# A change to a kernel

A Trainium2 kernel in raw Bass. Each change is traced through the code before it is run; then its result is given, and at the end why.

## The inputs

From the reference program:

~~~python
D_MODEL = 1024
BATCH = 1
SEQ = 512
DEPTH = 1
N_HEADS = 8
HEAD_DIM = 64
ATTN_WIDTH = N_HEADS * HEAD_DIM
MOBA_BLOCK = 256
MOBA_TOPK = 3
Q_CHUNK = 128
POOL_WINDOWS = (2, 4, 8, 16)
N_POOL_GROUPS = len(POOL_WINDOWS)
POOL_WIDTH = D_MODEL // 2
POOL_GROUP_IN = POOL_WIDTH // N_POOL_GROUPS
POOL_GROUP_OUT = D_MODEL // N_POOL_GROUPS
N_BRANCHES = 2
IN_PROJ_WIDTH = 3 * ATTN_WIDTH + POOL_WIDTH + N_BRANCHES * D_MODEL
N_EXPERT_GROUPS = 4
EXPERTS_PER_GROUP = 8
N_EXPERTS = N_EXPERT_GROUPS * EXPERTS_PER_GROUP
TOP_K_INNER = 2
EXPERT_HIDDEN = 256
N_ADA = 6
EPS = 1e-6
kernel_name = "hybrid_moba_pool_hiermoe_adaln"
_drawn_inputs = setup_inputs
def setup_inputs(seed: int = 0) -> dict:
    key = jax.random.key(seed)
    ks = jax.random.split(key, 24)
    f32 = jnp.float32
    L, D = DEPTH, D_MODEL
    def nrm(k, shape, s):
        return jax.random.normal(k, shape, f32) * s
    return {
        "x": nrm(ks[0], (BATCH, SEQ, D), 1.0),
        "c": nrm(ks[1], (BATCH, D), 1.0),
        "w_ada": nrm(ks[2], (L, D, N_ADA * D), 0.5 * D ** -0.5),
        "b_ada": nrm(ks[3], (L, N_ADA * D), 0.01),
        "norm1": 1.0 + nrm(ks[4], (L, D), 0.05),
        "w_in": nrm(ks[5], (L, D, IN_PROJ_WIDTH), D ** -0.5),
        "q_norm": 1.0 + nrm(ks[6], (L, HEAD_DIM), 0.05),
        "k_norm": 1.0 + nrm(ks[7], (L, HEAD_DIM), 0.05),
        "w_attn_up": nrm(ks[8], (L, ATTN_WIDTH, D), ATTN_WIDTH ** -0.5),
        "w_pool": nrm(ks[9], (L, N_POOL_GROUPS, POOL_GROUP_IN, POOL_GROUP_OUT), POOL_GROUP_IN ** -0.5),
        "pool_scale": 1.0 + nrm(ks[10], (L, D), 0.1),
        "w_out": nrm(ks[11], (L, D, D), D ** -0.5),
        "norm2": 1.0 + nrm(ks[12], (L, D), 0.05),
        "w_router_g": nrm(ks[13], (L, D, N_EXPERT_GROUPS), D ** -0.5),
        "b_router_g": nrm(ks[14], (L, N_EXPERT_GROUPS), 0.01),
        "w_router_e": nrm(ks[15], (L, D, N_EXPERTS), D ** -0.5),
        "b_router_e": nrm(ks[16], (L, N_EXPERTS), 0.01),
        "w1": nrm(ks[17], (L, N_EXPERT_GROUPS, EXPERTS_PER_GROUP, D, EXPERT_HIDDEN), D ** -0.5),
        "w3": nrm(ks[18], (L, N_EXPERT_GROUPS, EXPERTS_PER_GROUP, D, EXPERT_HIDDEN), D ** -0.5),
        "w2": nrm(ks[19], (L, N_EXPERT_GROUPS, EXPERTS_PER_GROUP, EXPERT_HIDDEN, D), EXPERT_HIDDEN ** -0.5),
    }
def setup_inputs(seed=0):
    import zlib
    import numpy as np
    out = dict(_drawn_inputs(seed))
    spreads = {}
    factors = {'b_ada': 4.5,
     'norm1': 5.324,
     'q_norm': 8.0,
     'k_norm': 8.0,
     'pool_scale': 3.319,
     'norm2': 3.939,
     'b_router_g': 8.0,
     'b_router_e': 8.0}
    for name, (base, spread) in spreads.items():
        noise = np.random.default_rng([zlib.crc32(name.encode()), seed]).standard_normal(out[name].shape)
        drawn = base * np.exp(spread * noise) if base else spread * noise
        out[name] = __import__('jax').numpy.asarray(drawn.astype(out[name].dtype))
    for name, factor in factors.items():
        out[name] = (out[name] * factor).astype(out[name].dtype)
    return out
~~~

## The kernel

This version passes the check below. Parts that the changes do not touch are left out, as marked.

~~~python
from contextlib import ExitStack
# ... lines 2 to 7 stand in the diff
ACT = mybir.ActivationFunctionType
AX = mybir.AxisListType
P = 128
T, D = 512, 1024
TT, KT = T // P, D // P
HEADS, HD = 8, 64
AW = HEADS * HD
HP = AW // P
PW = D // 2
WINDOWS = (2, 4, 8, 16)
NG, EPG = 4, 8
E = NG * EPG
# ... lines 20 to 23 left out
MAXB = 2 * T // SLOTS
# ... lines 25 to 31 left out
def hybrid_trunk(nc, x, c, w_ada, b_ada, norm1, w_in, q_norm, k_norm, w_attn_up, w_pool, pool_scale, w_out,
# ... lines 33 to 41 left out
    w3_v = w3.rearrange("l g e (p k) f -> (l g e) p (k f)", k=KT)
    w2_v = w2.rearrange("l g e (p k) n -> (l g e) p (k n)", k=FT)
    xn2_d = nc.dram_tensor("xn2_scratch", (T, D), F32).ap()
    y_d = nc.dram_tensor("y_scratch", (2 * T, D), F32).ap()
    ctx = ExitStack()
    with ctx:
        def sb(name, shape, dt=F32):
            return ctx.enter_context(nc.sbuf_tensor(name, shape, dt))
        def sem(name):
# ... lines 51 to 60 stand in the diff
        acc = sb("acc", [P, 2, D])
        probs = sb("probs", [P, 2, 2, CH])
        ident = sb("ident", [P, P])
        ones = sb("ones", [P, P])
        identb = sb("identb", [P, P], BF16)
        maskb = sb("maskb", [P, P], BF16)
        lowb = sb("lowb", [P, P], BF16)
        onesb = sb("onesb", [P, P], BF16)
        fold = sb("fold", [P, SLOTS])
        wr = sb("wr", [P, KT, NG + E])
        br = sb("br", [1, NG + E])
        cols = sb("cols", [P, 12, KT])
# ... lines 73 to 76 left out
        cth = cols[:, 10, :]
# ... lines 78 to 80 left out
        ss = sb("ss", [P, 2, 2, 8])
        nhalf = sb("nhalf", [P, 8])
        tokc = sb("tokc", [P, TT, 2], BF16)
        gidx = sb("gidx", [P, PAIRS], I32)
        sidx = sb("sidx", [P, PAIRS], I32)
        slotv = sb("slotv", [P, PAIRS, 4])
        iotas = sb("iotas", [P, 128])
        xtab = sb("xtab", [P, MAXB + 1], I32)
        cw = sb("cw", [P, 2, TT])
# ... lines 90 to 95 stand in the diff
                n *= s
            v = base[:, start:start + n]
            names = "abcd"[:len(shape)]
            if len(shape) == 1:
                return v
            return v.rearrange(f"p ({' '.join(names)}) -> p {' '.join(names)}", **dict(zip(names[1:], shape[1:])))
        AR = arena[:, :]
        OU = late[:, 0:8192]
        MG = late[:, 8192:12288]
        mergedT = MG.rearrange("p (k t) -> p k t", k=KT)
        slot = [carve(AR, 0, 4096), OU[:, 0:4096], OU[:, 4096:8192], carve(AR, 4096, 4096)]
        qT = carve(AR, 8192, HP, T)
        kT = carve(AR, 10240, HP, T)
        vt = carve(AR, 12288, TT, AW)
        pT = carve(AR, 14336, 4, T)
        attnT = carve(AR, 16384, HP, T)
        sg = carve(AR, 18432, KT, T)
# ... lines 113 to 119 left out
        xn2 = hT[:, :, :].rearrange("p a b -> p (a b)").rearrange("p (t d) -> p t d", t=TT)
# ... lines 121 to 123 left out
        HT = hT[:, :, :].rearrange("p a b -> p (a b)")
# ... lines 125 to 159 left out
        em, eq1, maskf, rm = (work(TT, E) for _ in range(4))
        maskm, oh2b = (work(TT * E // 2).bitcast(BF16).rearrange("p (t e) -> p t e", t=TT) for _ in range(2))
        tok1, tokg = (work(PAIRS) for _ in range(2))
        work = worker(route[:, :], ROUTE)
        oh1, oh2, rk = (work(TT, E) for _ in range(3))
        cnt = work(E)
        nx = [work(E) for _ in range(3)]
        xsum = st[:, 0:2 * MAXB].rearrange("p (h b) -> p h b", h=2)
        posf = work(2, TT)
# ... lines 169 to 184 stand in the diff
        c_loaded = sem("c_loaded")
        c_silu = sem("c_silu")
        small_loaded = sem("small_loaded")
        late_loaded = sem("late_loaded")
        cact_ready = sem("cact_ready")
        silu_ready = sem("silu_ready")
        sidx_ready = sem("sidx_ready")
        g_bias_loaded = sem("g_bias_loaded")
        consts_ready = sem("consts_ready")
        pool_link = sem("pool_link")
        chain = sem("chain")
        x_sq = sem("x_sq")
        x_var = sem("x_var")
        x_rstd = sem("x_rstd")
        xn_ready = sem("xn_ready")
        xT_ready = sem("xT_ready")
        hT_dve = sem("hT_dve")
        hT_act = sem("hT_act")
        ada_used = sem("ada_used")
        ada_rows_done = sem("ada_rows_done")
# ... lines 205 to 210 stand in the diff
        qk_sq = sem("qk_sq")
        qk_var = sem("qk_var")
        qk_rstd = sem("qk_rstd")
        qkT_ready = sem("qkT_ready")
        qkT_drained = sem("qkT_drained")
        pooled = sem("pooled")
        scores_ready = sem("scores_ready")
        negmax_ready = sem("negmax_ready")
        probs_raw = sem("probs_raw")
# ... lines 220 to 295 left out
                step(n, 0)
            with eng.Fori(1, TURNS - 1) as turn:
                for j in range(RING):
                    step(HEAD + j, turn)
            if before_last:
                before_last()
            for n in range(E - RING, E):
                step(n, 0)
        def reached(n, turn, m):
# ... lines 305 to 316 stand in the diff
            else:
                eng.wait_ge(unit_drained_act, u - U_V + 1)
        @block.sync
        def _(sp):
            sp.dma_start(cols[:, C_, :], c.rearrange("b (p k) -> (b p) k", k=KT)).then_inc(c_loaded, 16)
            for n, k in enumerate(CHUNKS):
                if n == 1:
# ... lines 324 to 349 stand in the diff
                sp.dma_start(w13[s][:, 1].rearrange("p k f -> p (k f)"), w3_v[e]).then_inc(w13_loaded[s], 16)
            def load2(e, s):
                sp.dma_start(w2s[s].rearrange("p k n -> p (k n)"), w2_v[e]).then_inc(w2_loaded[s], 16)
            def load_pair(n, turn):
                e = n + turn * RING
                for j in range(2):
                    sp.wait_ge(ab_done, e + (j + 1 - RING))
                    load13(e + j, (n + j) % RING)
                sp.wait_ge(y_done, turn * (RING // 2) + (n // 2 + 1 - RING // 2))
                for j in range(2):
                    load2(e + j, (n + j) % RING)
            for e in range(RING):
                if e == 4:
                    sp.wait_ge(yo_done, 2 * TT)
                load13(e, e)
                if e == 5:
                    sp.wait_ge(idx_psum, 2)
# ... lines 367 to 369 left out
            with sp.Fori(1, TURNS) as turn:
                for j in range(0, RING, 2):
                    load_pair(HEAD + j, turn)
            def overflow(b):
                e = sp.value_load(xtab[0:1, bass.ds(b, 1)], min_val=0, max_val=E - 1)
                for src, dst in ((w1_v, w13[0][:, 0].rearrange("p k f -> p (k f)")),
                                 (w3_v, w13[0][:, 1].rearrange("p k f -> p (k f)")),
                                 (w2_v, w2s[0].rearrange("p k n -> p (k n)"))):
                    sp.dma_start(dst, src[bass.ds(e, 1)].rearrange("o p n -> (o p) n")).then_inc(x_loaded_w, 16)
                sp.wait_ge(x_y, b + 1)
                sp.sem_inc(x_turns, 1)
            sp.wait_ge(y_done, PAIRS)
            overflow_blocks(sp, overflow)
            for i in range(3):
                sp.wait_ge(y_stored[i], 16 * len(range(i, PAIRS, 3)))
            sp.wait_ge(overflow_done, 1)
            for t in range(TT):
                sp.dma_start(yg[:, t].rearrange("p j d -> p (j d)"),
                             y_d[2 * P * t:2 * P * (t + 1), :].rearrange("(p j) d -> p (j d)", j=2)
                             ).then_inc(yg_loaded[t], 16)
            for t in range(TT):
                sp.wait_ge(out_ready, t + 1)
                sp.dma_start(out_v[t], xs[:, t, :]).then_inc(out_stored, 16)
            sp.wait_ge(out_stored, 16 * TT)
        @block.tensor
# ... lines 395 to 401 stand in the diff
                                               xn[:, t, k:D:KT], ident[:, :])
# ... lines 403 to 411 stand in the diff
                m = P * (u % 4)
# ... lines 413 to 422 stand in the diff
                pe.wait_ge(unit_drained_dve, u + 1)
                if u >= 2:
                    pe.wait_ge(qkT_drained, u - 1)
                for j in range(HP):
                    last = nc.tensor.transpose(bank[:, 4 + u % 2, P * j:P * (j + 1)],
                                               qn[:, u % 2, P * j:P * (j + 1)], ident[:, :])
                last.then_inc(qkT_ready, 1)
            def scores(a):
                j, qt = a // TT, a % TT
# ... lines 432 to 436 left out
                for h in range(2):
                    r = slice(HD * h, HD * (h + 1))
                    mm(bank[:, 2 + h, 0:n], qT[r, j, P * qt:P * (qt + 1)], kT[r, j, 0:n], start=True, stop=True)
                for h in range(2):
                    last = mm(bank[:, 2 + h, P * qt:n], identb[:, :], maskb[:, :], start=False, stop=True,
# ... lines 442 to 453 left out
            def pv(a):
# ... lines 455 to 461 left out
                for kt in range(qt + 1):
                    for h in range(2):
                        last = mm(bank[HD * h:HD * (h + 1), 6, q], vt[:, kt, P * j + HD * h:P * j + HD * (h + 1)],
                                  PT[:, a % 2, h, kt, :], start=kt == 0, stop=kt == qt)
                last.then_inc(attn_ready, 1)
            def side(*k):
                n = side_no[k]
                b = side_bank(n)
                if n > FIRST_A + 1:
                    pe.wait_ge(side_drained, n - 1)
                elif n == FIRST_A + 1:
                    pe.wait_ge(attn_drained, STEPS)
                elif n > 0:
                    pe.wait_ge(side_drained, n)
                if k[0] in ("g1", "g2"):
                    pe.wait_ge(ada_used, 2 if k[0] == "g1" else 8)
                    last = mm(bank[:, b, :], ones[:, :], acc[:, k[0] == "g2", CH * k[1]:CH * (k[1] + 1)],
                              start=True, stop=True)
                elif k[0] == "B":
                    m = k[1]
                    pe.wait_ge(pooled, m // 2 + 1)
                    if m == 0:
                        pe.wait_ge(late_loaded, 16 * LATE)
                    last = mm(bank[:, b, :], pw[:, m // 2, P * (m % 2):P * (m % 2) + P], pT[:, m // 2, :],
                              start=True, stop=True)
                elif k[0] == "cols":
                    pe.wait_ge(ada_used, 6)
                    for v in range(2):
                        for kk in range(KT):
                            last = mm(bank[:, b, 8 * v + kk:8 * v + kk + 1], acc[:, v, kk:D:KT], ones[:, 0:1],
                                      start=True, stop=True)
                else:
                    m = k[1]
                    if m == 0:
# ... lines 496 to 502 stand in the diff
                last.then_inc(side_done, 1)
            def ada_rows(v, part_half):
                n = 2 * v + part_half
                pe.wait_ge(slot_loaded[n], 16)
                w = slot[n].rearrange("p (k n) -> p k n", k=4)
                for kk in range(4):
                    k = 4 * part_half + kk
                    for h in range(2):
                        r = 32 * (2 * v + h)
                        last = mm(bank[r:r + 1, 7, :], cols[:, C_, k:k + 1], w[:, kk, CH * h:CH * (h + 1)],
                                  start=k == 0, stop=k == KT - 1, tile_position=(0, r))
                last.then_inc(ada_rows_done, 1)
            def ada_columns(v):
                pe.wait_ge(ada_rows_out, 2 * v + 2)
                for h in range(2):
                    r = 32 * (2 * v + h)
                    for m in range(KT):
                        last = mm(bank[SLOTS * h:SLOTS * (h + 1), 6, 8 * v + m:8 * v + m + 1],
# ... lines 521 to 538 left out
            for u in range(UNITS):
                a = u - U_P
                if 0 <= a < STEPS:
                    scores(a)
                unit_half(u, 0)
                if 1 <= u <= 8:
                    qk_transposes(u - 1)
                if 0 <= a - 1 < STEPS:
                    prob_transposes(a - 1)
# ... lines 548 to 561 stand in the diff
                n = 2 * t + h
                if n >= 2:
# ... lines 564 to 570 stand in the diff
                last.then_inc(yo_done, 1)
            def h2_transposes(t):
                pe.wait_ge(xn2_ready, t + 1)
                if t >= 2:
                    pe.wait_ge(h2T_dve, t - 1)
                    pe.wait_ge(h2T_act, t - 1)
                for k in range(KT):
                    last = nc.tensor.transpose(bank[:, 2 + 2 * (t % 2) + k % 2, P * (k // 2):P * (k // 2 + 1)],
                                               xn2[:, t, k:D:KT], ident[:, :])
                last.then_inc(h2T_psum, 1)
            def router(t):
# ... lines 582 to 584 left out
                for k in range(KT):
                    mm(o, h2T[:, t % 2, k, :], wr[:, k, :], start=k == 0, stop=False)
                mm(o, ones[0:1, :], br[:, :], start=False, stop=True).then_inc(logits_ready, 1)
            pe.wait_ge(side_drained, len(SIDE))
# ... lines 589 to 599 left out
            for t in range(TT):
                for s in range(t):
                    mm(bank[:, 7, 32 * t:32 * (t + 1)], onesb[:, :], maskv[:, s, :], start=s == 0, stop=False)
                mm(bank[:, 7, 32 * t:32 * (t + 1)], lowb[:, :], maskv[:, t, :], start=t == 0, stop=True)
            for s in range(TT):
                last = mm(bank[:, 7, 128:160], onesb[:, :], maskv[:, s, :], start=s == 0, stop=s == TT - 1)
            last.then_inc(rank_ready, 1)
            def slot_sums(g):
                pe.wait_ge(place_ready, g + 1)
                for q in IDX_GROUPS[g]:
                    for c, rhs in ((0, tokc[:, :, :]), (2, oh2b[:, :, 2 * q:2 * q + 2])):
                        for t in range(TT):
                            e = 2 * (q - IDX_GROUPS[g][0])
                            lhs = place[g][t][:, e:e + 2, :].rearrange("p e s -> p (e s)")
                            last = mm(idx_bank(g)[:, 4 * q + c:4 * q + c + 2], lhs, rhs[:, t, :],
# ... lines 615 to 627 left out
            def gate_up(n, turn):
# ... lines 629 to 635 left out
                for k in range(KT):
                    r = slice(SLOTS * (k % 2), SLOTS * (k % 2 + 1))
                    last = mm(bank[r, 2 + n % 2, :].rearrange("p (w f) -> p w f", w=2),
# ... lines 639 to 641 left out
            def fold_halves(n, turn):
# ... lines 643 to 646 left out
                for w in range(2):
                    for ft in range(FT):
                        last = mm(bank[:, 4 + n % 2, SLOTS * (2 * w + ft):SLOTS * (2 * w + ft + 1)],
                                  absb[:, n % 2, F * w + ft:F * (w + 1):FT], fold[:, :], start=True, stop=True)
                last.then_inc(st_done, 1)
            def down(n, turn):
# ... lines 653 to 659 left out
                for ft in range(FT):
                    for h in range(2):
                        for x, s in enumerate(slots):
                            last = mm(bank[SLOTS * x:SLOTS * (x + 1), 6 + h, :], hid[:, x, ft, :],
# ... lines 664 to 680 left out
            def overflow(b):
                pe.wait_ge(x_place, b + 1)
                for n in range(2 * TT):
                    mm(bank[0:SLOTS, 0, 0:2], xplace[:, n, :], tokc[:, n % TT, :],
                       start=n == 0, stop=n == 2 * TT - 1)
                for n in range(TT, 2 * TT):
                    last = mm(bank[0:SLOTS, 0, 2:3], xplace[:, n, :], onesb[:, 0:1],
# ... lines 688 to 696 left out
                for k in range(KT):
                    r = slice(SLOTS * (k % 2), SLOTS * (k % 2 + 1))
                    last = mm(bank[r, 2, :].rearrange("p (w f) -> p w f", w=2), xgT[:, k, 0:SLOTS],
# ... lines 700 to 702 left out
                for w in range(2):
                    for ft in range(FT):
                        last = mm(bank[:, 4, SLOTS * (2 * w + ft):SLOTS * (2 * w + ft + 1)],
# ... lines 706 to 708 left out
                for ft in range(FT):
                    for h in range(2):
                        last = mm(bank[0:SLOTS, 6 + h, :], hid[:, 0, ft, :],
# ... lines 712 to 716 left out
        def _(act):
            sc = nc.scalar
            act.dma_start(cols[:, N1, :], norm1.rearrange("b (p k) -> (b p) k", k=KT)).then_inc(small_loaded, 16)
            act.dma_start(cols[:, N2, :], norm2.rearrange("b (p k) -> (b p) k", k=KT)).then_inc(small_loaded, 16)
            act.dma_start(cols[:, BA:BA + 6, :], bada_v).then_inc(small_loaded, 16)
# ... lines 722 to 726 left out
            sc.activation(cth, cols[:, C_, :], ACT.Tanh, scale=0.5).then_inc(cact_ready, 1)
            for t in range(TT):
                act.wait_ge(x_loaded[t], 16)
                sc.activation(xn[:, t, :], xs[:, t, :], ACT.Square, accum_out=st[:, t:t + 1]).then_inc(x_sq, 1)
            for k in range(1, KT, 2):
                act.wait_ge(ab1_ready, 1)
                act.wait_ge(xT_ready, 4 if k < 6 else 8)
                sc.activation(hT[:, k, :], bank[:, k, :], ACT.Identity, bias=ab1[:, 1, k:k + 1],
                              scale=ab1[:, 0, k:k + 1]).then_inc(hT_act, 1)
            def attend_exp(a):
# ... lines 737 to 740 left out
                for h in range(2):
                    sc.activation(probs[:, a % 2, h, 0:n], bank[:, 2 + h, 0:n], ACT.Exp,
                                  bias=st[:, 18 + h + 4 * (a % 2):19 + h + 4 * (a % 2)],
                                  accum_out=st[:, 28 + h + 4 * (a % 2):29 + h + 4 * (a % 2)]).then_inc(probs_raw, 1)
            def attend_pt(a):
                n = P * (a % TT + 1)
                act.wait_ge(PT_ready, a + 1)
                if a >= 2:
                    act.wait_ge(attn_ready, a - 1)
                sc.copy(PT[:, a % 2].rearrange("p h k q -> p h (k q)")[:, :, 0:n],
                        bank[:, 4:6, 0:n]).then_inc(PT_drained, 1)
            def attend_out(a):
# ... lines 753 to 766 stand in the diff
                    if u >= 1:
                        act.wait_ge(qk_var, u)
                    sc.activation(sqbuf, bank[:, u % 2, :], ACT.Square).then_inc(qk_sq, 1)
                elif u < U_P:
                    sc.copy(vt[:, u - U_V, :], bank[:, u % 2, :]).then_inc(unit_drained_act, 1)
                elif u < U_GP:
                    sc.copy(pT[:, u - U_P, :], bank[:, u % 2, :]).then_inc(unit_drained_act, 1)
                else:
                    m = (u - U_GP) % KT
                    to = m if u >= U_GA else m % 2
                    if U_GP + 2 <= u <= U_GA:
                        act.wait_ge(side_drained, side_no[("B", min(m - 2 if u < U_GA else 7, 7))] + 1)
                    sc.activation(sg[:, to, :], bank[:, u % 2, :], ACT.Tanh, scale=0.5).then_inc(unit_drained_act, 1)
                if 0 <= a - 2 < STEPS:
                    attend_out(a - 2)
            def square(t):
                act.wait_ge(yo_drained, 2 * t + 2)
                if t == 0:
                    act.wait_ge(unit_done, UNITS)
                sc.activation(xn2[:, t, :], xs[:, t, :], ACT.Square,
                              accum_out=st[:, 8 + t:9 + t]).then_inc(x1_sq, 1)
            def modulate(t):
# ... lines 789 to 793 left out
                for k in range(1, KT, 2):
                    last = sc.activation(h2T[:, t % 2, k, :],
# ... lines 796 to 806 left out
            sc.activation(gexp, gdif, ACT.Exp).then_inc(exp_out, 1)
            act.wait_ge(exp_in, 2)
            sc.activation(edif, edif, ACT.Exp).then_inc(exp_out, 1)
            def modulate_gathered(n, turn):
# ... lines 811 to 814 left out
                for k in range(KT // 2, KT):
                    last = sc.activation(xgT[:, k, :], bank[:, 1, P * (k % 4):P * (k % 4 + 1)], ACT.Identity,
                                         bias=ab2[:, 1, k:k + 1], scale=ab2[:, 0, k:k + 1])
                last.then_inc(xgT_act, 1)
            def step(n, turn):
# ... lines 820 to 823 left out
                sc.copy(absb[:, b, :], bank[:, 2 + b, :]).then_inc(ab_drained, 1)
# ... lines 825 to 829 left out
                sc.activation(th[:, b].rearrange("p f s -> p (f s)"), bank[:, 4 + b, 0:FT * SLOTS],
# ... lines 831 to 834 left out
            def overflow(b):
                act.wait_ge(x_ab, b + 1)
                sc.copy(absb[:, 0, :], bank[:, 2, :]).then_inc(x_ab_drained, 1)
                act.wait_ge(x_st, b + 1)
                sc.activation(th[:, 0].rearrange("p f s -> p (f s)"), bank[:, 4, 0:FT * SLOTS],
                              ACT.Tanh, scale=0.5).then_inc(x_th, 1)
            overflow_blocks(act, overflow)
        @block.vector
        def _(dve):
            v = nc.vector
            count = [0]
            def link(ins):
                count[0] += 1
# ... lines 848 to 857 stand in the diff
                    dve.wait_ge(side_done, side_no[("cols",)] + 1)
                for kk in range(4):
                    cc = cols[:, C_, 4 * half + kk:4 * half + kk + 1]
                    if half == 0 and kk == 0:
                        ins = v.tensor_scalar(acc[:, b, :], w[:, kk, :], cc, None, ALU.mult)
                    else:
                        ins = v.scalar_tensor_tensor(out=acc[:, b, :], in0=w[:, kk, :], scalar=cc,
                                                     in1=acc[:, b, :], op0=ALU.mult, op1=ALU.add)
                    if kk < 3:
                        link(ins)
                ins.then_inc(ada_used, 1)
                dve.wait_ge(ada_used, ADA.index(k) + 1)
            dve.wait_ge(cact_ready, 1)
            link(v.scalar_tensor_tensor(out=cols[:, C_, :], in0=cth, scalar=1.0, in1=cols[:, C_, :],
                                        op0=ALU.add, op1=ALU.mult))
            ins = v.tensor_scalar(cols[:, C_, :], cols[:, C_, :], 0.5, None, ALU.mult)
# ... lines 874 to 882 left out
            def norm_cols(src, nrow, dst, jb_scale, jb_shift, done):
                link(v.tensor_tensor(dst[:, 1, :], src[:, 8:16], cols[:, BA + jb_shift, :], ALU.add))
                link(v.tensor_tensor(dst[:, 0, :], src[:, 0:8], cols[:, BA + jb_scale, :], ALU.add))
                v.scalar_tensor_tensor(out=dst[:, 0, :], in0=dst[:, 0, :], scalar=1.0, in1=cols[:, nrow, :],
                                       op0=ALU.add, op1=ALU.mult).then_inc(done, 1)
            for v_ in range(2):
                dve.wait_ge(ada_rows_done, 2 * v_ + 2)
                for r in (64 * v_, 64 * v_ + 32):
                    v.tensor_copy(rows[r:r + 1, :], bank[r:r + 1, 7, :]).then_inc(ada_rows_out, 1)
            dve.wait_ge(ada_cols_done, 1)
            norm_cols(bank[:, 6, :], N1, ab1, 1, 0, ab1_ready)
            dve.wait_ge(ab1_ready, 1)
            for k in range(0, KT, 2):
# ... lines 896 to 901 stand in the diff
                v.tensor_reduce(ss[:, b, 0, :], sqbuf.rearrange("p (h d) -> p h d", h=HEADS), AX.X,
                                ALU.add).then_inc(chain, 1)
                count[0] += 1
                dve.wait_ge(chain, count[0])
                v.tensor_scalar(ss[:, b, 0, :], ss[:, b, 0, :], 1.0 / HD, EPS, ALU.mult, ALU.add).then_inc(qk_var, 1)
            def qk_scale(u):
                b = u % 2
                dve.wait_ge(qk_rstd, u + 1)
                if u >= 2:
# ... lines 911 to 915 left out
            def qk_gain(u):
                dve.wait_ge(qkT_ready, u + 1)
                dst = (qT if u < 4 else kT)[:, :, P * (u % 4):P * (u % 4 + 1)]
                g = qkg[:, 0:1] if u < 4 else qkg[:, 1:2]
                v.tensor_scalar(dst, bank[:, 4 + u % 2, :].rearrange("p (j q) -> p j q", j=HP), g, None,
# ... lines 921 to 937 left out
            def side(*k):
                n = side_no[k]
                b = side_bank(n)
                dve.wait_ge(side_done, n + 1)
                if k[0] in ("g1", "g2"):
                    g = (g1b if k[0] == "g1" else g2b)[:, CH * k[1]:CH * (k[1] + 1)]
                    dve.wait_ge(g_bias_loaded, 32)
                    v.tensor_tensor(g, bank[:, b, :], g, ALU.add).then_inc(side_drained, 1)
                elif k[0] == "cols":
                    norm_cols(bank[:, b, :], N2, ab2, 4, 3, side_drained)
                elif k[0] == "B":
                    m = k[1]
                    if m == 0:
                        dve.wait_ge(xT_ready, 8)
                        dve.wait_ge(late_loaded, 16 * LATE)
                        link(v.tensor_scalar(cols[:, PS, :], cols[:, PS, :], 0.5, None, ALU.mult))
                    dve.wait_ge(unit_drained_act, U_GP - U_V + m + 1)
                    link(v.tensor_scalar(mergedT[:, m, :], bank[:, b, :], cols[:, PS, m:m + 1], None, ALU.mult))
                    v.scalar_tensor_tensor(out=mergedT[:, m, :], in0=sg[:, m % 2, :], scalar=1.0,
                                           in1=mergedT[:, m, :], op0=ALU.add, op1=ALU.mult).then_inc(side_drained, 1)
                else:
                    m = k[1]
                    dve.wait_ge(unit_drained_act, U_GA - U_V + m + 1)
                    link(v.scalar_tensor_tensor(out=sg[:, m, :], in0=sg[:, m, :], scalar=1.0, in1=bank[:, b, :],
# ... lines 962 to 968 stand in the diff
                    attend_max(a)
                if 1 <= u <= 8:
                    qk_gain(u - 1)
# ... lines 972 to 991 stand in the diff
                n = 2 * t + h
                dve.wait_ge(yo_done, n + 1)
                w = slice(CH * h, CH * (h + 1))
                tmp = acc[:, 0, w]
                link(v.tensor_tensor(tmp, bank[:, n % 2, :], g1b[:, w], ALU.mult))
                v.tensor_tensor(xs[:, t, w], tmp, xs[:, t, w], ALU.add).then_inc(yo_drained, 1)
            def modulate(t):
                dve.wait_ge(h2T_psum, t + 1)
                if t >= 2:
# ... lines 1001 to 1031 left out
            v.tensor_tensor(gdif, gl, bc(gbest, S4, 2), ALU.subtract).then_inc(exp_in, 1)
# ... lines 1033 to 1044 left out
            v.tensor_tensor(edif, best2, best1, ALU.subtract).then_inc(exp_in, 1)
# ... lines 1046 to 1063 left out
            def indices(g):
# ... lines 1065 to 1067 left out
                dst, tmp = tokg[:, a:b], tok1[:, a:b]
                link(v.tensor_tensor(tmp, slotv[:, a:b, 0], slotv[:, a:b, 1], ALU.add))
                link(v.tensor_scalar(dst, tmp, 0.0, float(OUT_OF_BOUNDS), ALU.is_equal, ALU.mult))
                link(v.scalar_tensor_tensor(out=dst, in0=dst, scalar=-1.0, in1=tmp, op0=ALU.add, op1=ALU.add))
# ... lines 1072 to 1129 left out
            def overflow_counts():
                link(v.tensor_scalar(nx[0], cnt, float(SLOTS), None, ALU.is_gt))
                for m in range(2, T // SLOTS):
# ... lines 1133 to 1142 left out
                for h in range(2):
                    half = incl[:, E // 2 * h:E // 2 * (h + 1)]
                    S = [P, E // 2, MAXB]
                    link(v.tensor_tensor(xcmp, bc(half, S, 2), iota_b.unsqueeze(1).broadcast_to(S), ALU.is_le))
# ... lines 1147 to 1154 left out
                link(v.tensor_tensor(cnt, incl, nx[0], ALU.subtract))
# ... lines 1156 to 1158 left out
                link(v.tensor_tensor(cnt, cnt, e64, ALU.subtract))
# ... lines 1160 to 1168 left out
            def overflow(b):
                v.tensor_scalar(xrel[:, :], posf.rearrange("p j t -> p (j t)"), xbase[:, :], None,
                                ALU.subtract).then_inc(x_rel, 1)
# ... lines 1172 to 1224 left out
        def _(pool):
            g = nc.gpsimd
            count = [0]
            def link(ins):
                count[0] += 1
                ins.then_inc(pool_link, 1)
                pool.wait_ge(pool_link, count[0])
# ... lines 1232 to 1264 left out
            pool.wait_ge(slot_loaded[0], 32)
            pool.dma_start(cols[:, PS, :], pool_scale.rearrange("b (m p) -> (b p) m", p=P),
# ... lines 1267 to 1277 left out
            for gi, w in enumerate(WINDOWS):
                pool.wait_ge(unit_drained_act, U_P - U_V + gi + 1)
                src, s, b = pT[:, gi, :], 1, 0
                while s < w:
                    dst = ptmp[b]
                    g.tensor_copy(dst[:, 0:s], src[:, 0:s])
                    link(g.tensor_tensor(dst[:, s:T], src[:, s:T], src[:, 0:T - s], ALU.add))
                    src, s, b = dst, 2 * s, 1 - b
                g.tensor_tensor(src[:, 0:w - 1], src[:, 0:w - 1], recip[:, 0:w - 1], ALU.mult)
                link(g.tensor_scalar(src[:, w - 1:T], src[:, w - 1:T], 1.0 / w, None, ALU.mult))
                g.tensor_tensor(pT[:, gi, :], src, pT[:, gi, :], ALU.subtract).then_inc(pooled, 1)
# ... lines 1289 to 1293 left out
            def gather(dst, ix, done):
                pool.indirect_dma_start(out=dst, out_offset=None, in_=xn2_d,
                                        in_offset=bass.IndirectOffsetOnAxis(ap=ix, axis=0),
                                        bounds_check=T - 1, oob_is_err=False).then_inc(done, 16)
            def scatter(src, ix, done):
                pool.indirect_dma_start(out=y_d, out_offset=bass.IndirectOffsetOnAxis(ap=ix, axis=0), in_=src,
                                        in_offset=None, bounds_check=2 * T - 1, oob_is_err=False).then_inc(done, 16)
# ... lines 1301 to 1328 left out
def kernel(**inputs):
# ... lines 1330 to 1339 left out
    args.append(nc.dram_tensor("out_0_dram", (1, T, D), F32, kind="ExternalOutput").ap())
# ... lines 1341 to 1343 left out
~~~

## The check

Each version is built for the chip and then run in the instruction-level simulator with its race detector on. The run must end, and the outputs must be finite and agree with the reference within bounds. A version can fail by a data race, a semaphore race, a deadlock, NaN or inf, wrong values, a read of memory that it has not written, or a refusal by the build. The simulator fills memory that was never written with NaN and refuses most reads of bytes that still belong to an earlier tile.

## Change 1, to the kernel above

~~~diff
--- before.py
+++ after.py
@@ -2,6 +2,7 @@
 import concourse.bass as bass
 from concourse import mybir
 F32 = mybir.dt.float32
+F32R = mybir.dt.float32r
 BF16 = mybir.dt.bfloat16
 I32 = mybir.dt.int32
 ALU = mybir.AluOpType
@@ -51,10 +52,13 @@
             return ctx.enter_context(nc.semaphore(name))
         bank = ctx.enter_context(nc.psum_tensor("bank", [P, 8, CH], F32))
         xs = sb("xs", [P, TT, D])
+        hT_at = nc.sbuf_base
         hT = sb("hT", [P, KT, T])
+        late_at = nc.sbuf_base
         late = sb("late", [P, 2 * 6144])
         g1b = sb("g1b", [P, D])
         g2b = sb("g2b", [P, D])
+        arena_at = nc.sbuf_base
         arena = sb("arena", [P, 4 * 6144])
         ROUTE = 3 * TT * E + 4 * E + 2 * TT
         route = sb("route", [P, ROUTE])
@@ -90,6 +94,10 @@
         xbase = sb("xbase", [P, 1])
         gidxx = sb("gidxx", [P, 1], I32)
         sidxx = sb("sidxx", [P, 1], I32)
+        hL = nc.alloc_sbuf_tensor_at("hT_low", [P, KT, T], F32R, offset=hT_at)
+        hH = nc.alloc_sbuf_tensor_at("hT_high", [P, KT, T], F32R, offset=arena_at + 4 * 4096)
+        wHL = nc.alloc_sbuf_tensor_at("w_in_parts", [P, 2, 2, KT, P], F32R, offset=late_at + 4 * 4096)
+        wH, wL = wHL[:, 0], wHL[:, 1]
         def carve(base, start, *shape):
             n = 1
             for s in shape:
@@ -169,16 +177,21 @@
         xcmp = carve(g1b[:, :], 768, E // 2, MAXB)
         xem = wr[:, :, :].rearrange("p k n -> p (k n)")[:, 0:TT * E].rearrange("p (t e) -> p t e", t=TT)
         ysb = [carve(PR, 1024, D), carve(RT, 0, D), carve(RT, D, D)]
-        CHUNKS = [("ada", 1, 0), ("ada", 1, 1), ("ada", 0, 0), ("ada", 0, 1), ("in", 0), ("in", 1), ("in", 2),
-                  ("ada", 2, 0), ("in", 3), ("ada", 2, 1), ("in", 6), ("ada", 3, 0), ("in", 7), ("ada", 3, 1),
-                  ("in", 4), ("ada", 4, 0), ("ada", 4, 1), ("in", 5), ("ada", 5, 0), ("ada", 5, 1), ("up",),
+        CHUNKS = [("ada", 1, 0), ("ada", 1, 1), ("ada", 0, 0), ("ada", 0, 1), ("in", 0), ("in", 1), ("ada", 2, 0),
+                  ("ada", 2, 1), ("ada", 3, 0), ("ada", 3, 1), ("in", 2), ("ada", 4, 0), ("ada", 4, 1),
+                  ("ada", 5, 0), ("ada", 5, 1), ("in", 3), ("in", 6), ("in", 7), ("in", 4), ("in", 5), ("up",),
                   ("out", 0), ("out", 1)]
+        SLOT = [0, 1, 2, 3, 0, 1, 2, 3, 2, 3, 0, 2, 3, 2, 3, 1, 0, 1, 0, 1, 0, 1, 2]
         at = {k: n for n, k in enumerate(CHUNKS)}
         ADA_NOW = CHUNKS[:4]
         ADA = [k for k in CHUNKS[4:] if k[0] == "ada"]
         IN = [k for k in CHUNKS if k[0] == "in"]
         UNITS = 4 * len(IN)
         U_V, U_P, U_GP, U_GA = 8, 12, 16, 24
+        def slot_of(k):
+            return SLOT[at[k]]
+        def turn_of(k):
+            return SLOT[:at[k] + 1].count(slot_of(k))
         STEPS = HP * TT
         slot_loaded = [sem(f"slot_loaded{i}") for i in range(4)]
         x_loaded = [sem(f"x_loaded{i}") for i in range(TT)]
@@ -205,6 +218,11 @@
         ada_rows_out = sem("ada_rows_out")
         ada_cols_done = sem("ada_cols_done")
         ab1_ready = sem("ab1_ready")
+        hT_used = sem("hT_used")
+        hH_ready = sem("hH_ready")
+        hL_ready = sem("hL_ready")
+        wH_ready = sem("wH_ready")
+        wL_ready = sem("wL_ready")
         unit_done = sem("unit_done")
         unit_drained_dve = sem("unit_drained_dve")
         unit_drained_act = sem("unit_drained_act")
@@ -305,12 +323,15 @@
             return n >= m if isinstance(turn, int) else True
         xplace = MG.bitcast(BF16)[:, 0:2 * TT * SLOTS].rearrange("p (n s) -> p n s", s=SLOTS)
         block = ctx.enter_context(nc.Block())
-        SIDE = ([("g1", 0), ("g1", 1)] + [("B", m) for m in range(KT)] + [("cols",), ("g2", 0), ("g2", 1)]
+        SIDE = ([("g1", 0), ("g1", 1), ("cols",), ("g2", 0), ("g2", 1)] + [("B", m) for m in range(KT)]
                 + [("A", m) for m in range(KT)])
         side_no = {k: n for n, k in enumerate(SIDE)}
         FIRST_A = side_no[("A", 0)]
         def side_bank(n):
             return 7 if n < FIRST_A or (n - FIRST_A) % 2 == 0 else 6
+        def unit_weights(u):
+            w = slot[slot_of(IN[u // 4])].rearrange("p (k n) -> p k n", k=KT)
+            return w[:, :, P * (u % 4):P * (u % 4 + 1)]
         def drained(eng, u):
             if u < U_V:
                 eng.wait_ge(unit_drained_dve, u + 1)
@@ -324,26 +345,32 @@
                     for t in range(TT):
                         sp.dma_start(xs[:, t, :], x_v[t]).then_inc(x_loaded[t], 16)
                 if n >= 4:
-                    old = CHUNKS[n - 4]
+                    old = CHUNKS[max(m for m in range(n) if SLOT[m] == SLOT[n])]
                     if old[0] == "in":
-                        sp.wait_ge(unit_done, 4 * (IN.index(old) + 1))
+                        units = 4 * (IN.index(old) + 1)
+                        if units <= U_P:
+                            sp.wait_ge(unit_done, units)
+                        else:
+                            sp.wait_ge(wL_ready, units - U_P)
                     elif old in ADA_NOW:
                         sp.wait_ge(ada_rows_done, ADA_NOW.index(old) + 1)
                     else:
                         sp.wait_ge(ada_used, ADA.index(old) + 1)
+                if k == ("out", 1):
+                    sp.wait_ge(unit_done, UNITS)
                 if k[0] == "ada":
                     src = ada_v[:, 4 * k[2]:4 * k[2] + 4, D * k[1]:D * (k[1] + 1)]
-                    dst = slot[n % 4].rearrange("p (k n) -> p k n", k=4)
+                    dst = slot[SLOT[n]].rearrange("p (k n) -> p k n", k=4)
                 elif k[0] == "in":
                     src = win_v[:, :, CH * k[1]:CH * (k[1] + 1)]
-                    dst = slot[n % 4].rearrange("p (k n) -> p k n", k=KT)
+                    dst = slot[SLOT[n]].rearrange("p (k n) -> p k n", k=KT)
                 elif k[0] == "up":
                     src = wup_v
-                    dst = slot[n % 4].rearrange("p (k n) -> p k n", k=HP)
+                    dst = slot[SLOT[n]].rearrange("p (k n) -> p k n", k=HP)
                 else:
                     src = wout_v[:, :, CH * k[1]:CH * (k[1] + 1)]
-                    dst = slot[n % 4].rearrange("p (k n) -> p k n", k=KT)
-                sp.dma_start(dst, src).then_inc(slot_loaded[n % 4], 16)
+                    dst = slot[SLOT[n]].rearrange("p (k n) -> p k n", k=KT)
+                sp.dma_start(dst, src).then_inc(slot_loaded[SLOT[n]], 16)
             sp.wait_ge(side_drained, len(SIDE))
             def load13(e, s):
                 sp.dma_start(w13[s][:, 0].rearrange("p k f -> p (k f)"), w1_v[e]).then_inc(w13_loaded[s], 16)
@@ -395,7 +422,7 @@
         def _(pe):
             mm = nc.tensor.matmul
             def chunk_here(k):
-                pe.wait_ge(slot_loaded[at[k] % 4], 16 * (at[k] // 4 + 1))
+                pe.wait_ge(slot_loaded[slot_of(k)], 16 * turn_of(k))
             def x_transposes(ks, t):
                 for k in ks:
                     last = nc.tensor.transpose(bank[:, k, P * t:P * (t + 1)],
@@ -403,9 +430,11 @@
                 last.then_inc(xT_ready, 1)
             def unit_half(u, h):
                 ch = IN[u // 4]
-                w = slot[at[ch] % 4].rearrange("p (k n) -> p k n", k=KT)
+                w = slot[slot_of(ch)].rearrange("p (k n) -> p k n", k=KT)
                 if h == 0:
-                    if u % 4 == 0:
+                    if u >= U_P:
+                        pe.wait_ge(wL_ready, u - U_P + 1)
+                    elif u % 4 == 0:
                         chunk_here(ch)
                     if u >= 2:
                         drained(pe, u - 2)
@@ -413,10 +442,17 @@
                 for k in range(4 * h, 4 * h + 4):
                     if u == 0:
                         pe.wait_ge(hT_act if k % 2 else hT_dve, k // 2 + 1)
+                    if u == U_P:
+                        pe.wait_ge(hL_ready, k + 1)
                     if u < U_P:
                         last = mm(bank[:, u % 2, :], hT[:, k, m:m + P], w[:, k, :], start=k == 0, stop=k == 7)
+                        if u == U_P - 1 and k < KT - 1:
+                            last.then_inc(hT_used, 1)
                     else:
-                        last = mm(bank[:, u % 2, :], w[:, k, m:m + P], hT[:, k, :], start=k == 0, stop=k == 7)
+                        b = u % 2
+                        mm(bank[:, b, :], wH[:, b, k, :], hH[:, k, :], start=k == 0, stop=False)
+                        mm(bank[:, b, :], wH[:, b, k, :], hL[:, k, :], start=False, stop=False)
+                        last = mm(bank[:, b, :], wL[:, b, k, :], hH[:, k, :], start=False, stop=k == 7)
                 if h == 1:
                     last.then_inc(unit_done, 1)
             def qk_transposes(u):
@@ -496,7 +532,7 @@
                         pe.wait_ge(side_drained, n)
                         chunk_here(("up",))
                         pe.wait_ge(attn_drained, STEPS)
-                    wu = slot[at[("up",)] % 4].rearrange("p (k n) -> p k n", k=HP)
+                    wu = slot[slot_of(("up",))].rearrange("p (k n) -> p k n", k=HP)
                     for kk in range(HP):
                         last = mm(bank[:, b, :], wu[:, kk, P * m:P * (m + 1)], attnT[:, kk, :],
                                   start=kk == 0, stop=kk == HP - 1)
@@ -548,14 +584,14 @@
                 unit_half(u, 1)
                 if 0 <= a - 2 < STEPS:
                     pv(a - 2)
-                if u in (U_P, U_P + 1):
-                    side("g1", u - U_P)
+                if u in (3, 4):
+                    side("g1", u - 3)
+                if u == 8:
+                    side("cols")
+                if u in (11, 12):
+                    side("g2", u - 11)
                 if U_GP + 1 <= u <= U_GA:
                     side("B", u - 1 - U_GP)
-                if u == 27:
-                    side("cols")
-            side("g2", 0)
-            side("g2", 1)
             for m in range(KT):
                 side("A", m)
             def project(t, h):
@@ -564,7 +600,7 @@
                     pe.wait_ge(yo_drained, n - 1)
                 if t == 0:
                     chunk_here(("out", h))
-                w = slot[at[("out", h)] % 4].rearrange("p (k n) -> p k n", k=KT)
+                w = slot[slot_of(("out", h))].rearrange("p (k n) -> p k n", k=KT)
                 for k in range(KT):
                     last = mm(bank[:, n % 2, :], mergedT[:, k, P * t:P * (t + 1)], w[:, k, :],
                               start=k == 0, stop=k == KT - 1)
@@ -753,14 +789,27 @@
                 act.wait_ge(attn_ready, a + 1)
                 sc.copy(attnT[:, a // TT, P * (a % TT):P * (a % TT + 1)],
                         bank[:, 6, P * (a % 4):P * (a % 4 + 1)]).then_inc(attn_drained, 1)
+            def weights_high(u):
+                k = IN[u // 4]
+                if u < U_P + 2:
+                    act.wait_ge(ada_used, len(ADA))
+                else:
+                    act.wait_ge(unit_done, u - 1)
+                act.wait_ge(slot_loaded[slot_of(k)], 16 * turn_of(k))
+                sc.copy(wH[:, u % 2], unit_weights(u)).then_inc(wH_ready, 1)
             for u in range(UNITS):
                 a = u - U_P
+                if U_P <= u + 1 < UNITS:
+                    weights_high(u + 1)
+                if u == U_P - 1:
+                    for k in range(KT):
+                        sc.copy(hH[:, k, :], hT[:, k, :]).then_inc(hH_ready, 1)
                 if 0 <= a < STEPS:
                     attend_exp(a)
                 if 0 <= a - 1 < STEPS:
                     attend_pt(a - 1)
                 act.wait_ge(unit_done, u + 1)
-                if u == 3:
+                if u == 0:
                     act.dma_start(g1b[:, :], b_ada[0, 2 * D:3 * D].partition_broadcast(P)).then_inc(g_bias_loaded, 16)
                     act.dma_start(g2b[:, :], b_ada[0, 5 * D:6 * D].partition_broadcast(P)).then_inc(g_bias_loaded, 16)
                 if u < U_V:
@@ -848,10 +897,10 @@
                 ins.then_inc(chain, 1)
                 dve.wait_ge(chain, count[0])
             def ada(k):
-                n, part, half = at[k], k[1], k[2]
+                part, half = k[1], k[2]
                 b = {2: 0, 3: 1, 4: 0, 5: 1}[part]
-                w = slot[n % 4].rearrange("p (k n) -> p k n", k=4)
-                dve.wait_ge(slot_loaded[n % 4], 16 * (n // 4 + 1))
+                w = slot[slot_of(k)].rearrange("p (k n) -> p k n", k=4)
+                dve.wait_ge(slot_loaded[slot_of(k)], 16 * turn_of(k))
                 if half == 0 and part == 4:
                     dve.wait_ge(side_done, 2)
                 if half == 0 and part == 5:
@@ -896,6 +945,10 @@
                 dve.wait_ge(xT_ready, 4 if k < 6 else 8)
                 v.tensor_scalar(hT[:, k, :], bank[:, k, :], ab1[:, 0, k:k + 1], ab1[:, 1, k:k + 1],
                                 ALU.mult, ALU.add).then_inc(hT_dve, 1)
+            def weights_low(u):
+                dve.wait_ge(wH_ready, u - U_P + 1)
+                v.tensor_tensor(wL[:, u % 2], unit_weights(u), wH[:, u % 2].bitcast(F32),
+                                ALU.subtract).then_inc(wL_ready, 1)
             def qk_norm(u):
                 b = u % 2
                 dve.wait_ge(qk_sq, u + 1)
@@ -962,7 +1015,7 @@
                                                 op0=ALU.add, op1=ALU.mult))
                     v.scalar_tensor_tensor(out=mergedT[:, m, :], in0=sg[:, m, :], scalar=0.5, in1=mergedT[:, m, :],
                                            op0=ALU.mult, op1=ALU.add).then_inc(side_drained, 1)
-            ADA_AT = {9: 0, 11: 1, 13: 2, 17: 3, 22: 4, 25: 5}
+            ADA_AT = {1: 0, 2: 1, 3: 2, 4: 3, 6: 4, 7: 5, 9: 6, 10: 7}
             for u in range(UNITS):
                 a = u - U_P
                 if 0 <= a < STEPS:
@@ -972,20 +1025,29 @@
                 if u < U_V:
                     qk_norm(u)
                     qk_scale(u)
-                if u in (U_P + 1, U_P + 2):
-                    side("g1", u - U_P - 1)
+                if u in (4, 5):
+                    side("g1", u - 4)
+                if u == 9:
+                    side("cols")
+                if u in (12, 13):
+                    side("g2", u - 12)
                 if U_GP + 2 <= u <= U_GA + 1:
                     side("B", u - 2 - U_GP)
+                if U_P <= u + 1 < UNITS:
+                    weights_low(u + 1)
                 if 0 <= a < STEPS:
                     attend_norm(a)
                 if u in ADA_AT:
                     ada(ADA[ADA_AT[u]])
-                if u == 28:
-                    side("cols")
-                    ada(ADA[6])
-            ada(ADA[7])
-            side("g2", 0)
-            side("g2", 1)
+                if u == U_P - 1:
+                    for k in range(KT):
+                        if k < KT - 1:
+                            dve.wait_ge(hT_used, k + 1)
+                        else:
+                            dve.wait_ge(unit_done, U_P)
+                        dve.wait_ge(hH_ready, k + 1)
+                        v.tensor_tensor(hL[:, k, :], hT[:, k, :], hH[:, k, :].bitcast(F32),
+                                        ALU.subtract).then_inc(hL_ready, 1)
             for m in range(KT):
                 side("A", m)
             def residual(t, h):
~~~

### Trace

1. Hunks in order.
- `F32R` added.
- Three `nc.sbuf_base` marks taken before `hT`, `late`, `arena`.
- `hL`, `hH`, `wHL` placed at offsets over existing buffers.
- `CHUNKS` reordered, `SLOT` table and `slot_of`/`turn_of` replace `n % 4`.
- Five semaphores added: `hT_used`, `hH_ready`, `hL_ready`, `wH_ready`, `wL_ready`.
- `SIDE` puts `cols` and `g2` before B; `unit_weights` is new.
- SP reuse waits are rewritten.
- PE units from `U_P` run three F32R matmuls per k; the sides move to u=3,4,8,11,12.
- ACT gains `weights_high`, the `hH` copies and an earlier bias DMA.
- DVE gains `weights_low` and the `hL` loop; `ADA_AT` and the sides move.

2. Where do the overlays lie? `late_at + 4 * 4096` bytes is element 4096 of `late`. `wHL` has 2*2*8*128 = 4096 elements, so it covers `OU[:, 4096:8192]`, which is slot 2. `arena_at + 4 * 4096` with 8*512 elements is `carve(AR, 4096, 4096)`, slot 3. `hL` is exactly `hT`. qT begins at 8192 and MG at 8192 of `late`, so neither is touched. No new space is taken.

3. Slot turns by hand. Slot 0 holds chunks 0,4,10,16,18,20; slot 1 holds 1,5,15,17,19,21; slot 2 holds 2,6,8,11,13,22; slot 3 holds 3,7,9,12,14. in3 is turn 3 (48), in6 turn 4 (64), ada(5,1) turn 5 (80), out1 turn 6 (96). `ada_rows` still uses slots 0..3 at 16, and the pool wait `slot_loaded[0], 32` still means in0.

4. SP reuse waits. n=6,7 wait on `ada_rows_done` 3,4. n=8,9 wait `ada_used` 1,2. n=10 waits `unit_done` 4; n=11..14 wait `ada_used` 3,4,5,6; n=15 waits `unit_done` 8; n=16 waits 12. n=17..21 wait `wL_ready` 4,8,12,16,20. Does `wL_ready` cover ACT's read of the slot too? `weights_low` first does `dve.wait_ge(wH_ready, u - U_P + 1)`, so it does. n=22 waits `ada_used` 7 and `unit_done` 32, after the last use of `wHL`. Each load of a slot is issued only after the previous load was consumed, so a full count cannot mix two DMAs.

5. Does the earlier ada schedule turn in a circle? DVE at u=1,2 does ada 0,1 (part 2), at u=3,4 part 3. PE at u=3 issues g1 0 after `unit_half(3,1)`, waiting `ada_used` 2, which DVE reaches at u=2. PE at u=4 waits `side_drained` 1, given by DVE's side at u=4, which needs only `side_done` 1 and `g_bias_loaded` 32. ACT issues those DMAs at u=0. DVE at u=6 does ada 4 with `side_done` 2, reached by PE at u=4. Its chunk 11 needs `unit_done` 4 and `ada_used` 3. This runs through.

6. Continuing: PE at u=8 runs `cols` with `ada_used` 6 (DVE u=7) and `side_drained` 2. acc[0] then holds part 4 and acc[1] part 3, as `norm_cols(..., 4, 3)` expects. DVE at u=9 drains `cols`, then ada 6 waits `side_done` 3 before overwriting acc[1]. Ada 7 follows at u=10. PE at u=11 waits `ada_used` 8 and `side_drained` 3; at u=12 it waits `side_drained` 4, given by DVE's u=12 side before anything that needs PE beyond scores(0). The order of `SIDE` matches both engines, and `FIRST_A` stays 13.

7. Is bank 7 free at u=3? The x transposes filled bank 7 for k=7, and ACT reads it into `hT[:, 7]`. Unit 0 waits `hT_act` 4, so PE holds that. The ada rows were read before `ada_rows_out`, which `ada_columns` waits on. Other unit traffic uses banks 0,1 (units), 2,3 (scores), 4,5 (transposes), 6 (pv). Bank 7 is clean.

8. acc, g1b and ab2 are now written early. Could sqbuf, qn or rows share acc's bytes? The definitions of sqbuf, qn, rows and ab2 are in left-out lines. `ada` first wrote acc at u=9 and now writes it at u=1, while qk scratch is live until u=8. The printed lines give acc its own allocation and show no carve over it; this stays an unclosed doubt.

9. `weights_high(12)` at ACT u=11: waits `ada_used` 8, so both slots 2 and 3 have been read, then `slot_loaded[1]` 48. It writes `wH[:, 0]`. For u=14 it waits `unit_done` 13, meaning unit 12, which used half 0, is finished. For u=31 it waits 30, unit 29 finished. ACT has already waited that value in the preceding trip, so nothing new blocks. `weights_low` inherits the order through `wH_ready`.

10. hH and hL at u=11. ACT copies `hT[:, k]` to slot 3 after the `ada_used` wait; DVE-written even k reach ACT through `unit_done` 11, since unit 0 waited `hT_dve`. DVE overwrites `hT[:, k]` in place after `hT_used` k+1 (`unit_done` 12 for k=7) and `hH_ready` k+1. Do earlier units still read `hT`? The Trainium skill's TensorE page says matmuls start and complete in program order, so unit 11's matmul k covers units 0..10. PE unit 12 waits `hL_ready` k+1, which implies `hH_ready`.

11. Circle at u=11/12? DVE's wait for `unit_done` 12 needs PE unit 11, which needs `drained(9)` from ACT u=9. ACT's `weights_high(12)` and hH copies at u=11 need only ada and SP. PE's unit 12 needs `wL_ready` 1 and `hL_ready`, both from DVE u=11. At u=12 DVE runs attend_max(0), the g2 side, weights_low(13); `wH_ready` 2 is ACT's first act of u=12. Open.

12. A late trip, u=24: ACT does weights_high(25), attend_exp(12), attend_pt(11), waits `unit_done` 25, then waits for B 7, drained by DVE at u=25. DVE at u=24 needs `wH_ready` 14, issued at the start of ACT's trip, and `probs_raw`, issued before the wait. PE at u=24 needs `drained(22)` and `wL_ready` 13. No cycle. The last trip, u=31, calls no weights.

13. Operands and arithmetic. Both operands of each new matmul are F32R, written as F32R by ACT or DVE, N=512 in one bank, only the first matmul has `start`, and only the last `stop`. DVE's two SBUF inputs start at partition 0. The sum hH*wH + hL*wH + hH*wL drops only the product of the remainders, so values stay close. `tensor_tensor` in place is one element to one element. The Trainium skill does not say what precision F32R keeps, but the split carries the remainder.

14. After the loop: `xn2` over `hT` is written behind `unit_done` UNITS, which still covers `hL`. Expert loads wait `side_drained` 21, after all units, so slots 2 and 3 are free.

15. Weighing: no printed line gives a fault. The riskiest new access is DVE's overwrite of `hT` as `hL`, closed by `dve.wait_ge(hT_used, k + 1)` with `dve.wait_ge(hH_ready, k + 1)`. Remaining doubts are hidden aliases of acc and the allocation at fixed offsets. The forecast is a pass, with a race over acc as the likeliest alternative.

Verdict before the run: it passes the check (chance of passing: 76 in 100).

### Result

The version passed the check.

## Why change 1 passed

A near version deadlocked:

~~~text
DeadlockException: Deadlock detected!
simulate(): machine quiescent with 47 timeline(s) still parked — deadlock:
  core 0 I-1215: parked on SemWait { wait: SyncWait { sync_type: semaphore, id: 152, ant_name: Some("attn_drained"), wait_mode: sem_ge_imm, wait_value: Some(11), wait_reg: None }, receive_overhead_ns: 29 }
  core 0 I-2718: parked on SemWait { wait: SyncWait { sync_type: semaphore, id: 154, ant_name: Some("side_drained"), wait_mode: sem_ge_imm, wait_value: Some(13), wait_reg: None }, receive_overhead_ns: 8 }
[cut]
~~~

From that version to this one:

~~~diff
--- before.py
+++ after.py
@@ -1021,6 +1021,4 @@
                 if 0 <= a < STEPS:
                     attend_max(a)
-                if U_P <= u + 1 < UNITS:
-                    weights_low(u + 1)
                 if 1 <= u <= 8:
                     qk_gain(u - 1)
@@ -1036,4 +1034,6 @@
                 if U_GP + 2 <= u <= U_GA + 1:
                     side("B", u - 2 - U_GP)
+                if U_P <= u + 1 < UNITS:
+                    weights_low(u + 1)
                 if 0 <= a < STEPS:
                     attend_norm(a)
~~~

The narrow place is ACT's trip u=24. There `act.wait_ge(side_drained, side_no[("B", min(m - 2 if u < U_GA else 7, 7))] + 1)` asks for side_no 12 plus 1, so 13, which is B 7 drained. DVE drains B 7 only at u=25 (`side("B", u - 2 - U_GP)`).

In the near version DVE's u=25 calls `weights_low(26)` before that side. It waits for `wH_ready` 15, but ACT issues `weights_high(26)` only at the start of trip 25, behind its wait for 13. Each engine waits for the other.

The message fits: `side_drained` 13 is likely ACT's wait, and `attn_drained` 11 comes from `attend_out(10)`, later in the same ACT trip, so its waiter is likely PE's `pv`, whose wait line is left out. The list is cut and names no engine.

In this version `side("B", ...)` precedes `weights_low(u + 1)`. B 7 needs `side_done` 13 from PE's u=24 and `unit_drained_act` 16, which ACT gives in trip 23, so ACT is released. The rule, from code and message: an engine must not wait for its partner's later work ahead of the instruction that the partner is parked on. The pass is the simulator's; no chip run was made.

The trace in hindsight. Step 12 met the right wait: ACT at u=24 "waits for B 7, drained by DVE at u=25". It then tested DVE only at u=24, and "No cycle" was written without tracing u=25, where the order of `side("B", 7)` and `weights_low(26)`, which needs `wH_ready` 15, decides. The outcome is right, the deciding order unclosed. One clause is false, without harm to the outcome: step 14 calls slot 2 free at `side_drained` 21, but chunk 22, out1, lies there (`SLOT` ends in 2), and PE's `project` reads it only after the A sides. SP waits `yo_done` for those reads only at `e == 4`; where the expert buffers lie is in left-out lines. Step 8 rested on left-out definitions (sqbuf, qn, rows, ab2); the passing run settles its aliasing doubt in the simulator only, and likewise the fixed-offset overlays of step 2. For step 13, the pass shows the F32R split stays within the check's bounds there; chip precision was not run.

To carry over. When a change adds waits between two in-order engines inside a loop, trace the trip in which one engine waits for work the other does a trip later, and check that this work precedes the new wait in that later trip.
